# A change to a kernel

A Trainium2 kernel in Tile. Each change is traced through the code before it is run; then its result is given, and at the end why.

## The reference

~~~python
import math
import jax, jax.numpy as jnp
from jax import lax
import numpy as np
D_MODEL = 1024
BATCH = 1
SEQ = 1024
DEPTH = 2
N_MIXERS = 2
N_HEADS = 8
QK_HEAD_DIM = 128
V_HEAD_DIM = 128
KV_RANK = 256
IDX_HEADS = 8
IDX_HEAD_DIM = 64
TOPK_MAX = 256
Q_BLOCK = 128
A_IN = N_HEADS * QK_HEAD_DIM + KV_RANK + IDX_HEADS * IDX_HEAD_DIM + IDX_HEAD_DIM + IDX_HEADS
GMLP_HALF = 2 * D_MODEL
GMLP_GROUPS = 8
GMLP_GROUP_DIM = GMLP_HALF // GMLP_GROUPS
CHUNK = 128
D_FF = -(-8 * D_MODEL // (3 * 256)) * 256
N_MOD = 6
EPS = 1e-6
N_A = (DEPTH + 1) // 2
N_B = DEPTH // 2
kernel_name = 'hybrid_dsa_gmlp_swiglu_adaln'
def rmsnorm(x, g):
    xf = x.astype(jnp.float32)
    y = xf * lax.rsqrt(jnp.mean(xf * xf, axis=-1, keepdims=True) + EPS)
    return (y * g.astype(jnp.float32)).astype(x.dtype)
def layernorm(x, g, b):
    xf = x.astype(jnp.float32)
    mu = jnp.mean(xf, axis=-1, keepdims=True)
    xc = xf - mu
    var = jnp.mean(xc * xc, axis=-1, keepdims=True)
    return (xc * lax.rsqrt(var + EPS) * g.astype(jnp.float32) + b.astype(jnp.float32)).astype(x.dtype)
def modulate(h, shift, scale):
    return h * (1 + scale[:, None, :]) + shift[:, None, :]
def dsa_mixer(h, w_in, g_kv, g_kidx, b_kidx, w_uk, w_uv, w_o):
    B, T, _ = h.shape
    proj = h @ w_in
    o1 = N_HEADS * QK_HEAD_DIM
    o2 = o1 + KV_RANK
    o3 = o2 + IDX_HEADS * IDX_HEAD_DIM
    o4 = o3 + IDX_HEAD_DIM
    q = proj[..., :o1].reshape(B, T, N_HEADS, QK_HEAD_DIM)
    c_kv = rmsnorm(proj[..., o1:o2], g_kv)
    q_idx = proj[..., o2:o3].reshape(B, T, IDX_HEADS, IDX_HEAD_DIM)
    k_idx = layernorm(proj[..., o3:o4], g_kidx, b_kidx)
    w_idx = proj[..., o4:] * (IDX_HEADS ** -0.5 * IDX_HEAD_DIM ** -0.5)
    q_lat = jnp.einsum('bthd,hdr->bthr', q, w_uk) * (QK_HEAD_DIM ** -0.5)
    top_k = min(TOPK_MAX, T // 4)
    nb = T // Q_BLOCK
    key_pos = jnp.arange(T)
    def to_blocks(a):
        return a.reshape(B, nb, Q_BLOCK, *a.shape[2:]).swapaxes(0, 1)
    def block(args):
        qi_b, wi_b, ql_b, start = args
        q_pos = start + jnp.arange(Q_BLOCK)
        causal = key_pos[None, :] <= q_pos[:, None]
        logits = jnp.einsum('bqhd,bsd->bqhs', qi_b, k_idx).astype(jnp.float32)
        score = jnp.einsum('bqhs,bqh->bqs', jax.nn.relu(logits), wi_b.astype(jnp.float32))
        score = jnp.where(causal[None], score, -jnp.inf)
        _, idx = lax.top_k(score, top_k)
        valid = idx <= q_pos[None, :, None]
        c_sel = jax.vmap(lambda cb, ib: cb[ib])(c_kv, idx)
        att = jnp.einsum('bqhr,bqkr->bqhk', ql_b, c_sel).astype(jnp.float32)
        att = jnp.where(valid[:, :, None, :], att, -jnp.inf)
        p = jax.nn.softmax(att, axis=-1).astype(c_sel.dtype)
        return jnp.einsum('bqhk,bqkr->bqhr', p, c_sel)
    starts = jnp.arange(nb, dtype=jnp.int32) * Q_BLOCK
    o_lat = lax.map(block, (to_blocks(q_idx), to_blocks(w_idx), to_blocks(q_lat), starts))
    o_lat = o_lat.swapaxes(0, 1).reshape(B, T, N_HEADS, KV_RANK)
    o = jnp.einsum('bthr,hrd->bthd', o_lat, w_uv).reshape(B, T, N_HEADS * V_HEAD_DIM)
    return o @ w_o
def gmlp_mixer(h, w_in, ln_g, ln_b, w_s, b_s, w_out):
    B, T, _ = h.shape
    z = jax.nn.gelu(h @ w_in, approximate=False)
    u = z[..., :GMLP_HALF]
    v = layernorm(z[..., GMLP_HALF:], ln_g, ln_b)
    nc = T // CHUNK
    v = v.reshape(B, nc, CHUNK, GMLP_GROUPS, GMLP_GROUP_DIM)
    w_causal = w_s * jnp.tril(jnp.ones((CHUNK, CHUNK), dtype=w_s.dtype))
    mixed = jnp.einsum('gts,bcsge->bctge', w_causal, v) + b_s.T[:, :, None]
    y = u * mixed.reshape(B, T, GMLP_HALF)
    return y @ w_out
def swiglu(h, w_gate, w_up, w_down):
    return (jax.nn.silu(h @ w_gate) * (h @ w_up)) @ w_down
def setup_inputs(seed: int = 0) -> dict:
    key = jax.random.key(seed)
    ks = jax.random.split(key, 24)
    f32 = jnp.float32
    nrm = lambda k, shape, s: jax.random.normal(k, shape, f32) * s
    D = D_MODEL
    return {
        'x': nrm(ks[0], (BATCH, SEQ, D), 1.0),
        'c': nrm(ks[1], (BATCH, D), 1.0),
        'mod_w': nrm(ks[2], (DEPTH, D, N_MOD * D), 0.5 * D ** -0.5),
        'mod_b': nrm(ks[3], (DEPTH, N_MOD * D), 0.02),
        'norm_mix_g': 1.0 + nrm(ks[4], (DEPTH, D), 0.02),
        'norm_ffn_g': 1.0 + nrm(ks[5], (DEPTH, D), 0.02),
        'a_w_in': nrm(ks[6], (N_A, D, A_IN), D ** -0.5),
        'a_g_kv': 1.0 + nrm(ks[7], (N_A, KV_RANK), 0.02),
        'a_g_kidx': 1.0 + nrm(ks[8], (N_A, IDX_HEAD_DIM), 0.02),
        'a_b_kidx': nrm(ks[9], (N_A, IDX_HEAD_DIM), 0.02),
        'a_w_uk': nrm(ks[10], (N_A, N_HEADS, QK_HEAD_DIM, KV_RANK), QK_HEAD_DIM ** -0.5),
        'a_w_uv': nrm(ks[11], (N_A, N_HEADS, KV_RANK, V_HEAD_DIM), KV_RANK ** -0.5),
        'a_w_o': nrm(ks[12], (N_A, N_HEADS * V_HEAD_DIM, D), (N_HEADS * V_HEAD_DIM) ** -0.5),
        'b_w_in': nrm(ks[13], (N_B, D, 2 * GMLP_HALF), D ** -0.5),
        'b_ln_g': 1.0 + nrm(ks[14], (N_B, GMLP_HALF), 0.02),
        'b_ln_b': nrm(ks[15], (N_B, GMLP_HALF), 0.02),
        'b_w_s': nrm(ks[16], (N_B, GMLP_GROUPS, CHUNK, CHUNK), 0.5 * CHUNK ** -0.5),
        'b_b_s': 1.0 + nrm(ks[17], (N_B, GMLP_GROUPS, CHUNK), 0.1),
        'b_w_out': nrm(ks[18], (N_B, GMLP_HALF, D), GMLP_HALF ** -0.5),
        'ffn_w_gate': nrm(ks[19], (DEPTH, D, D_FF), D ** -0.5),
        'ffn_w_up': nrm(ks[20], (DEPTH, D, D_FF), D ** -0.5),
        'ffn_w_down': nrm(ks[21], (DEPTH, D_FF, D), D_FF ** -0.5),
        'final_g': 1.0 + nrm(ks[22], (D,), 0.02),
    }
def reference(x, c, mod_w, mod_b, norm_mix_g, norm_ffn_g, a_w_in, a_g_kv, a_g_kidx, a_b_kidx,
              a_w_uk, a_w_uv, a_w_o, b_w_in, b_ln_g, b_ln_b, b_w_s, b_b_s, b_w_out,
              ffn_w_gate, ffn_w_up, ffn_w_down, final_g):
    c_act = jax.nn.silu(c)
    for layer in range(DEPTH):
        mod = c_act @ mod_w[layer] + mod_b[layer]
        sh1, sc1, g1, sh2, sc2, g2 = jnp.split(mod, N_MOD, axis=-1)
        h = modulate(rmsnorm(x, norm_mix_g[layer]), sh1, sc1)
        j = layer // N_MIXERS
        if layer % N_MIXERS == 0:
            y = dsa_mixer(h, a_w_in[j], a_g_kv[j], a_g_kidx[j], a_b_kidx[j],
                          a_w_uk[j], a_w_uv[j], a_w_o[j])
        else:
            y = gmlp_mixer(h, b_w_in[j], b_ln_g[j], b_ln_b[j], b_w_s[j], b_b_s[j], b_w_out[j])
        x = x + g1[:, None, :] * y
        h = modulate(rmsnorm(x, norm_ffn_g[layer]), sh2, sc2)
        x = x + g2[:, None, :] * swiglu(h, ffn_w_gate[layer], ffn_w_up[layer], ffn_w_down[layer])
    return rmsnorm(x, final_g)
_drawn_inputs = setup_inputs
def setup_inputs(seed=0):
    import zlib
    import numpy as np
    out = dict(_drawn_inputs(seed))
    spreads = {}
    factors = {'norm_mix_g': 6.774,
     'norm_ffn_g': 6.822,
     'a_g_kv': 8.0,
     'a_g_kidx': 8.0,
     'a_b_kidx': 8.0,
     'b_ln_g': 47.854,
     'b_ln_b': 47.556,
     'final_g': 8.227,
     'b_b_s': 3.395}
    for name, (base, spread) in spreads.items():
        noise = np.random.default_rng([zlib.crc32(name.encode()), seed]).standard_normal(out[name].shape)
        drawn = base * np.exp(spread * noise) if base else spread * noise
        out[name] = __import__('jax').numpy.asarray(drawn.astype(out[name].dtype))
    for name, factor in factors.items():
        out[name] = (out[name] * factor).astype(out[name].dtype)
    return out
~~~

## The kernel

This version passes the check below. Parts that the changes do not touch are left out, as marked.

~~~python
from contextlib import ExitStack
import concourse.bass as bass
import concourse.tile as tile
from concourse import mybir
from concourse.masks import make_identity
from concourse._compat import with_exitstack
F32 = mybir.dt.float32
F32R = mybir.dt.float32r
BF16 = mybir.dt.bfloat16
I32 = mybir.dt.int32
I16 = mybir.dt.int16
AF = mybir.ActivationFunctionType
ALU = mybir.AluOpType
PSUM = bass.MemoryType.PSUM
DRAM = bass.MemoryType.DRAM
P = 128
D = 1024
T = 1024
KT = 8
CW = 512
NH = 8
NB = 8
TOPK = 256
FT = 22
GE = 16
EPS = 1e-6
NEG = -3.0e38
ATT_SCALE = 128 ** -0.5
IDX_SCALE = (8 ** -0.5) * (64 ** -0.5)
VSTEP = (1, 2)
SKEW = 4
SK1 = 3
SK0 = 2
V_MODB, V_NMIX, V_NFFN, V_FIN, V_GKV, V_LNG, V_LNB, V_N = 0, 96, 112, 128, 136, 138, 154, 170
@with_exitstack
def trunk(ctx, tc, xT, c, modT, vec, kgb, w_idx, w_a, wuk, wuv, wo, wg, wu, wd,
          bwu, bwv, bwo, bws, bbs, outT):
    nc = tc.nc
    PE, DVE, ACT, POOL, SP = nc.tensor, nc.vector, nc.scalar, nc.gpsimd, nc.sync
    cst = ctx.enter_context(tc.tile_pool(name="cst", bufs=1))
    pg = ctx.enter_context(tc.tile_pool(name="pg", bufs=37))
    wrp = ctx.enter_context(tc.tile_pool(name="wrp", bufs=2))
    wsp = ctx.enter_context(tc.tile_pool(name="wsp", bufs=8))
    tmp = ctx.enter_context(tc.tile_pool(name="tmp", bufs=4))
    sm = ctx.enter_context(tc.tile_pool(name="sm", bufs=4))
    psa = ctx.enter_context(tc.tile_pool(name="psa", bufs=4, space=PSUM))
    psb = ctx.enter_context(tc.tile_pool(name="psb", bufs=4, space=PSUM))
    drm = ctx.enter_context(tc.tile_pool(name="drm", bufs=1, space=DRAM))
    def page(name, dt=F32):
        return pg.tile([P, 1024], dt, name=name, tag="pg")
    def t2(name, dt=F32):
        return tmp.tile([P, CW], dt, name=name, tag="t2")
    def pa(name):
        return psa.tile([P, CW], F32, name=name, tag="pa")
    def pb(name):
        return psb.tile([P, CW], F32, name=name, tag="pb")
    def hl(name):
        t = pg.tile([P, 2, CW], F32R, name=name, tag="pg")
        return t[:, 0, :], t[:, 1, :]
    def f(ap):
        return ap.bitcast(F32)
    def split_w(src, n, name, pool=None, eng=None, rpool=None):
        pl_, tag = pool or (wsp, "ws")
        rp, rtag = rpool or (wrp, "wr")
        r = rp.tile([P, 1024], F32, name=name + "r", tag=rtag)
        SP.dma_start(r[:, :n], src)
        h = pl_.tile([P, 1024], F32R, name=name + "h", tag=tag)
        l = pl_.tile([P, 1024], F32R, name=name + "l", tag=tag)
        ACT.copy(h[:, :n], r[:, :n])
        (eng or DVE).tensor_sub(l[:, :n], r[:, :n], f(h[:, :n]))
        return h, l
    def kslices(hl, n, w=P):
        h, l = hl
        return [(h[:, k * w:(k + 1) * w], l[:, k * w:(k + 1) * w]) for k in range(n)]
    def mm3(ps, st, mv, first, last):
        sh, sl = st
        mh, ml = mv
        PE.matmul(ps, sh, mh, start=first, stop=False)
        PE.matmul(ps, sh, ml, start=False, stop=False)
        PE.matmul(ps, sl, mh, start=False, stop=last)
    def acc_mm(ps, sts, mvs):
        n = len(sts)
        for i in range(n):
            mm3(ps, sts[i], mvs[i], i == 0, i == n - 1)
    def evac(ps, hi, lo):
        ACT.copy(hi, ps)
        DVE.tensor_sub(lo, ps, f(hi))
    SUM_ENG = {1: POOL, 2: POOL, 5: DVE, 6: POOL, 7: POOL}
    LO_ENG = {1: DVE, 2: DVE, 3: DVE, 4: POOL, 5: DVE, 6: DVE, 7: POOL}
    UA_ENG = POOL
    ident = cst.tile([P, P], F32, name="ident")
    make_identity(nc, ident)
    ones = cst.tile([P, P], F32, name="ones")
    DVE.memset(ones, 1.0)
    V = cst.tile([P, V_N], F32, name="V")
# ... lines 96 to 100 left out
    modv = [cst.tile([P, 48], F32, name=f"modv{l}") for l in range(2)]
    asc = [[cst.tile([P, KT], F32, name=f"asc{l}{s}") for s in range(2)] for l in range(2)]
    def mod_dot(l, j, m=None):
        if m is None:
            m = wrp.tile([P, 1024], F32, name="md", tag="wr")
        SP.dma_start(m, modT[l, j])
        dot = sm.tile([P, 1], F32, name="dot")
        DVE.scalar_tensor_tensor(m, m, 1.0, cact, op0=ALU.mult, op1=ALU.mult, accum_out=dot)
        DVE.tensor_add(modv[l][:, j:j + 1], dot, V[:, V_MODB + 48 * l + j:V_MODB + 48 * l + j + 1])
    def mod_a(l, s, k):
        gcol = (V_NFFN if s else V_NMIX) + 8 * l + k
        j = 24 * s + 8 + k
        DVE.scalar_tensor_tensor(asc[l][s][:, k:k + 1], modv[l][:, j:j + 1], 1.0, V[:, gcol:gcol + 1],
                                 op0=ALU.add, op1=ALU.mult)
    def rsqrt_small(v, n):
        s = sm.tile([P, 8], F32, name="rs_s")
        ACT.activation(s[:, :n], v, AF.Sqrt)
        y0 = sm.tile([P, 8], F32, name="rs_y0")
        DVE.reciprocal(y0[:, :n], s[:, :n])
        t = sm.tile([P, 8], F32, name="rs_t")
        DVE.tensor_mul(t[:, :n], y0[:, :n], y0[:, :n])
        DVE.scalar_tensor_tensor(t[:, :n], t[:, :n], -0.5, v, op0=ALU.mult, op1=ALU.mult)
        y = sm.tile([P, 8], F32, name="rs_y")
        DVE.scalar_tensor_tensor(y[:, :n], t[:, :n], 1.5, y0[:, :n], op0=ALU.add, op1=ALU.mult)
        return y
    def rstd_bcast(xs, n_feat, acc=None, sqs=None, mid=None):
# ... lines 127 to 136 left out
        v = sm.tile([P, 8], F32, name="var")
# ... lines 138 to 143 left out
        dg = t2("dg")
        DVE.tensor_mul(dg.rearrange("p (b t) -> p b t", b=4), ident[:, None, :].to_broadcast([P, 4, P]),
                       y[:, :4, None].to_broadcast([P, 4, P]))
        rb = pb("rb")
        PE.matmul(rb, ones, dg, start=True, stop=True)
        return rb
    def norm_k(x, rb, a, sh, k):
        xr = t2("xr")
        DVE.tensor_mul(xr, x, rb)
        h = t2("hf")
        ACT.activation(h, xr, AF.Identity, scale=a[:, k:k + 1], bias=sh[:, k:k + 1])
        hi, lo = hl("h")
        ACT.copy(hi, h)
        (POOL if k % 2 else DVE).tensor_sub(lo, h, f(hi))
        return hi, lo
    def norm_chunk(xp, ch, a, sh):
        cs = slice(ch * CW, ch * CW + CW)
        rb = rstd_bcast([x[:, cs] for x in xp], D)
        return [norm_k(xp[k][:, cs], rb, a, sh, k) for k in range(KT)]
    x0 = [page("x0") for _ in range(KT)]
    for ch in range(2):
# ... lines 165 to 169 left out
    for ch in range(2):
        cs = slice(ch * CW, ch * CW + CW)
        ACT.copy(rbs[:, cs], rstd_bcast([x[:, cs] for x in x0], D, acc0[:, cs], [t[:, cs] for t in sq0]))
    def mod_first(k):
        mod_dot(0, 8 + k, page("md"))
        mod_dot(0, k, page("md"))
        mod_a(0, 0, k)
# ... lines 177 to 180 left out
    kwp = [psa.tile([P, CW], F32, name="kw_ps", tag="pa") for _ in range(2)]
# ... lines 182 to 185 left out
    def q_in(hlk, ch):
        return [t[:, Q0:] for t in hlk] if ch == 0 else hlk
    for k in range(KT):
        for ch in range(2):
# ... lines 190 to 193 left out
        for ch in range(2):
            mm3(kwp[ch][:72], wis[k], h0[ch][k], k == 0, k == KT - 1)
        for (i, ch), p in qip.items():
# ... lines 197 to 199 left out
    for ch in range(2):
# ... lines 201 to 203 left out
    def q_slot(h, ch):
        if ch == 0:
            return qiA[h // 4][:, (h % 4) * 256:(h % 4 + 1) * 256]
        return qiB[h // 2][:, (h % 2) * CW:(h % 2 + 1) * CW]
    def q_out(i, ch, p):
        n = CW if ch else CW - Q0
        q0, q1 = q_slot(2 * i, ch), q_slot(2 * i + 1, ch)
        ACT.copy(q0[0:64], p[0:64, :n])
        DVE.tensor_sub(q0[64:128], p[0:64, :n], f(q0[0:64]))
        ACT.copy(q1[64:128], p[64:128, :n])
        DVE.tensor_sub(q1[0:64], p[64:128, :n], f(q1[64:128]))
    for (i, ch), p in qip.items():
# ... lines 216 to 223 left out
    for ch in range(2):
# ... lines 225 to 228 left out
    gb = cst.tile([P, 2, 64], F32, name="gb")
    SP.dma_start(gb, kgb.to_broadcast([P, 128]).rearrange("p (a d) -> p a d", a=2))
    mv = cst.tile([P, NB, 2], F32, name="mv")
    for b in range(NB):
        st6 = sm.tile([P, 6], F32, name="st6")
        DVE.bn_stats(st6, kn[:, b, 0:64])
        DVE.bn_aggr(mv[:, b, :], st6)
    kv_ = sm.tile([P, NB], F32, name="kvar")
# ... lines 237 to 246 left out
    aw = cst.tile([P, NB, 8], F32, name="aw")
    sg = cst.tile([P, NB, 8], F32, name="sg")
# ... lines 249 to 252 left out
    for ch in range(2):
# ... lines 254 to 257 left out
    ckv = [(page("ch", F32R), page("cl", F32R)) for _ in range(2)]
    def ckv_chunk(ch):
        cs = slice(ch * CW, ch * CW + CW)
        craw = page("cr").rearrange("p (a t) -> p a t", a=2)
        for i in range(2):
            p = pb("c_ps")
            acc_mm(p, wc[i], h0[ch])
            ACT.copy(craw[:, i, :], p)
        rb = rstd_bcast([craw[:, i, :] for i in range(2)], 256)
        for i in range(2):
            cr = craw[:, i, :]
            DVE.scalar_tensor_tensor(cr, cr, V[:, V_GKV + i:V_GKV + i + 1], rb, op0=ALU.mult, op1=ALU.mult)
            ACT.copy(ckv[i][0][:, cs], cr)
            POOL.tensor_sub(ckv[i][1][:, cs], cr, f(ckv[i][0][:, cs]))
    ckv_chunk(0)
    blocks = list(range(2, NB))
    ng = len(blocks)
    groups = ((0, 1), (2, 3), (4, 5))
    sc, bias = {}, {}
    p24 = page("sc")
    sc[2], sc[4] = p24[:, :384], p24[:, 384:1024]
    for qb in (3, 5):
        sc[qb] = page("sc")[:, :(qb + 1) * P]
    for qb in (6, 7):
        sc[qb] = wsp.tile([P, 1024], F32, name="scw", tag="ws")[:, :(qb + 1) * P]
    for qbs in ((3, 2, 1, 0), (5, 4), (7, 6)):
        t = pg.tile([P, 2048], BF16, name="bias", tag="pg")
        o = 0
        for qb in qbs:
            bias[qb] = t[:, o:o + (qb + 1) * P]
            o += (qb + 1) * P
    for qb in range(2):
        n = (qb + 1) * P
        POOL.memset(bias[qb], 0.0)
        dgn = bias[qb][:, qb * P:n]
        POOL.affine_select(out=dgn, in_=dgn, compare_op=ALU.is_ge, fill=NEG, base=0,
                           pattern=[[-1, P]], channel_multiplier=1)
    def idx_scores(qb):
        n = (qb + 1) * P
        s_ = sc[qb]
        for s0 in range(0, n, CW):
            w = min(CW, n - s0)
            for h in range(8):
                p = pa("lg_ps")
                c0 = (qb - 4) * P if qb >= 4 else (qb - 2) * P
                q = q_slot(h, qb // 4)[:, c0:c0 + P]
                PE.matmul(p[:, :w], q, kiH[:, s0:s0 + w], start=True, stop=False)
                PE.matmul(p[:, :w], q, kiL[:, s0:s0 + w], start=False, stop=True)
                r = p
                ACT.activation(r[:, :w], p[:, :w], AF.Relu, scale=aw[:, qb, h:h + 1])
                if h == 0:
                    DVE.tensor_scalar(s_[:, s0:s0 + w], r[:, :w], sg[:, qb, 0:1], None, op0=ALU.mult)
                else:
                    DVE.scalar_tensor_tensor(s_[:, s0:s0 + w], r[:, :w], sg[:, qb, h:h + 1], s_[:, s0:s0 + w],
                                             op0=ALU.mult, op1=ALU.add)
        dgn = s_[:, qb * P:n]
        POOL.affine_select(out=dgn, in_=dgn, compare_op=ALU.is_ge, fill=NEG, base=0,
                           pattern=[[-1, P]], channel_multiplier=1)
    er = pg.tile([P, 2, 1024], BF16, name="er", tag="pg")
    cnt = cst.tile([P, ng], F32, name="cnt")
    sgn = cst.tile([P, ng], F32, name="sgn")
    nth = cst.tile([P, ng], F32, name="nth")
    cand = cst.tile([P, ng], I32, name="cand")
    rej = cst.tile([P, ng], I32, name="rej")
    need = cst.tile([P, ng], F32, name="need")
    lim = cst.tile([P, ng], F32, name="lim")
    for i, qb in enumerate(blocks):
        POOL.memset(lim[:, i:i + 1], float(2 * TOPK - (qb + 1) * P))
    def count_ge(i, th):
        DVE.tensor_scalar(bias[blocks[i]], sc[blocks[i]], th, None, op0=ALU.is_ge, op1=ALU.add,
                          accum_out=cnt[:, i:i + 1])
    def topk_high(g):
        gs = slice(g[0], g[-1] + 1)
        for i in g:
            count_ge(i, 0.0)
        DVE.tensor_scalar(cand[:, gs], cnt[:, gs], float(TOPK), -1.0, op0=ALU.is_lt, op1=ALU.mult)
        DVE.tensor_scalar(cand[:, gs], cand[:, gs], 1 << 30, None, op0=ALU.bitwise_xor)
        for bit in range(30, 15, -1):
            DVE.tensor_scalar(nth[:, gs], f(cand[:, gs]), -0.999999, -2.0 ** -125, op0=ALU.mult, op1=ALU.add)
            for i in g:
                hw = sc[blocks[i]].bitcast(BF16).rearrange("p (n u) -> p n u", u=2)[:, :, 1]
                ACT.activation(bias[blocks[i]], hw, AF.Sign, bias=nth[:, i:i + 1], scale=1.0,
                               accum_out=sgn[:, i:i + 1])
            DVE.tensor_tensor(rej[:, gs], sgn[:, gs], lim[:, gs], op=ALU.is_lt)
            DVE.tensor_scalar(rej[:, gs], rej[:, gs], float(1 << bit), None, op0=ALU.mult)
            DVE.scalar_tensor_tensor(cand[:, gs], rej[:, gs], 1 << (bit - 1), cand[:, gs],
                                     op0=ALU.bitwise_xor, op1=ALU.bitwise_xor)
    def topk_low(g):
        gs = slice(g[0], g[-1] + 1)
        for bit in range(15, -1, -1):
            for i in g:
                count_ge(i, f(cand[:, i:i + 1]))
            DVE.tensor_scalar(rej[:, gs], cnt[:, gs], float(TOPK), float(1 << bit), op0=ALU.is_lt, op1=ALU.mult)
            DVE.scalar_tensor_tensor(cand[:, gs], rej[:, gs], (1 << bit) >> 1, cand[:, gs],
                                     op0=ALU.bitwise_xor, op1=ALU.bitwise_xor)
        for i in g:
            qb = blocks[i]
            n = (qb + 1) * P
            th = f(cand[:, i:i + 1])
            e, rk = er[:, 0, :n], er[:, 1, :n].bitcast(I16)
            DVE.tensor_scalar(bias[qb], sc[qb], th, None, op0=ALU.is_gt, op1=ALU.add, accum_out=cnt[:, i:i + 1])
            DVE.tensor_scalar(need[:, i:i + 1], cnt[:, i:i + 1], -1.0, float(TOPK), op0=ALU.mult, op1=ALU.add)
            DVE.tensor_scalar(e, sc[qb], th, None, op0=ALU.is_equal)
            DVE.tensor_tensor_scan(rk, e, e, 0.0, op0=ALU.add, op1=ALU.bypass)
            DVE.scalar_tensor_tensor(e, rk, need[:, i:i + 1], e, op0=ALU.is_le, op1=ALU.mult)
            DVE.scalar_tensor_tensor(bias[qb], bias[qb], -1.0, e, op0=ALU.add, op1=ALU.add)
            ACT.activation(bias[qb], bias[qb], AF.Copy, scale=-NEG)
    q_d = drm.tile([NH, P, T], F32, name="q_d")
    o_d = drm.tile([NH, P, CW], F32, name="o_d")
    WQ = {}
    def q_load(h):
        if h < NH:
            WQ[h] = kslices(split_w(w_a[h], 1024, "wq", eng=POOL), KT)
    def q_proj(h):
        w = WQ[h]
        q = wsp.tile([P, 1024], F32, name="qT", tag="ws")
        for ch in range(2):
            p = pb("q_ps")
            acc_mm(p, w, h0[ch])
            ACT.copy(q[:, ch * CW:(ch + 1) * CW], p)
        SP.dma_start(q_d[h], q)
        q_load(h + 1)
    mod_q = [(0, j) for j in range(16, 48)] + [(1, j) for j in range(48)]
    def filler(n=3, pages=False):
        for _ in range(n):
            if mod_q:
                mod_dot(*mod_q.pop(0), page("md") if pages else None)
    q_load(0)
    for i in groups[0]:
        idx_scores(blocks[i])
    for i in groups[2]:
        idx_scores(blocks[i])
    ckv_chunk(1)
    for h in range(0, 1):
        q_proj(h)
    for i in groups[1]:
        idx_scores(blocks[i])
    for h in range(1, 8):
        q_proj(h)
    topk_high(groups[0])
    topk_high(groups[2])
    topk_low(groups[0])
    topk_high(groups[1])
    topk_low(groups[2])
    topk_low(groups[1])
    def split_pg(src, n, name):
        r = wrp.tile([P, 1024], F32, name=name + "r", tag="wr")
        SP.dma_start(r[:, :n], src)
        h, l = hl(name)
        ACT.copy(h[:, :n], r[:, :n])
        POOL.tensor_sub(l[:, :n], r[:, :n], f(h[:, :n]))
        return h, l
    K = [[None] * NH for _ in range(2)]
    VV = [[None] * 4 for _ in range(2)]
    def prep(h, ch):
        cs = slice(ch * CW, ch * CW + CW)
        hp = h // 2
        wk = kslices(split_pg(wuk[h], 256, "wk"), 2)
        K[ch][h] = kh, kl = hl("k")
        p = pa("k_ps")
        acc_mm(p, wk, [(a[:, cs], b[:, cs]) for a, b in ckv])
        evac(p, kh, kl)
        if h % 2 == 0:
            wv = kslices(split_pg(wuv[hp], 512, "wv"), 2, 256)
            VV[ch][hp] = vh, vl = page("vh", F32R), page("vl", F32R)
            for b2 in range(2):
                p = pa("v_ps")
                for s in range(2):
                    b = 4 * ch + 2 * b2 + s
                    acc_mm(p[:, s * 256:(s + 1) * 256],
                           [(hh[:, b * P:(b + 1) * P], ll[:, b * P:(b + 1) * P]) for hh, ll in ckv], wv)
                evac(p, vh[:, b2 * CW:(b2 + 1) * CW], vl[:, b2 * CW:(b2 + 1) * CW])
        q = t2("q")
        SP.dma_start(q, q_d[h, :, cs])
        qh, ql = hl("q")
        ACT.copy(qh, q)
        POOL.tensor_sub(ql, q, f(qh))
        return qh, ql
    def scores(h, ch, q, Sp):
        qh, ql = q
        for qs in range(4):
            qb = 4 * ch + qs
            n = (qb + 1) * P
            if n > CW or qs in (0, 3):
                S = wsp.tile([P, 1024], F32, name="S", tag="ws")
                off = 0
            else:
                off = qs * (qs + 1) // 2 * P
            S_ = S[:, off:off + n]
            Sp.append(S_)
            nm = sm.tile([P, 4], F32, name="nm")
            for ci, s0 in enumerate(range(0, n, CW)):
                w_ = min(CW, n - s0)
                kh, kl = K[ci][h]
                p = pa("s_ps")
                mm3(p[:, :w_], (qh[:, qs * P:(qs + 1) * P], ql[:, qs * P:(qs + 1) * P]),
                    (kh[:, :w_], kl[:, :w_]), True, True)
                DVE.tensor_tensor_reduce(S_[:, s0:s0 + w_], p[:, :w_], bias[qb][:, s0:s0 + w_], 1.0,
                                         (nm[:, 0:1] if ci else NEG), ALU.add, ALU.max,
                                         accum_out=nm[:, ci:ci + 1])
                lastc = ci
            DVE.tensor_scalar(nm[:, 2:3], nm[:, lastc:lastc + 1], -ATT_SCALE, None, op0=ALU.mult)
            den = sm.tile([P, 2], F32, name="den")
            ACT.activation(S_, S_, AF.Exp, bias=nm[:, 2:3], scale=ATT_SCALE, accum_out=den[:, 0:1])
            DVE.reciprocal(den[:, 1:2], den[:, 0:1])
            ACT.activation(S_, S_, AF.Copy, scale=den[:, 1:2])
            yield
    oB = []
    def values(h, ch, Sp):
        nsb = 4 * (ch + 1)
        po = pa("o_ps")
        for sb in range(nsb):
            q0 = max(0, sb - 4 * ch)
            p = pb("pt_ps")
            for qs in range(q0, 4):
                PE.transpose(p[:, qs * P:(qs + 1) * P], Sp[qs][:, sb * P:(sb + 1) * P], ident)
            c0 = q0 * P
            ph, pl = hl("pT")
            ACT.copy(ph[:, c0:], p[:, c0:])
            DVE.tensor_sub(pl[:, c0:], p[:, c0:], f(ph[:, c0:]))
            vo = (sb % 4) * 256 + (h % 2) * P
            vh, vl = VV[sb // 4][h // 2]
            mm3(po[:, c0:], (vh[:, vo:vo + P], vl[:, vo:vo + P]),
                (ph[:, c0:], pl[:, c0:]), sb == 0, sb == nsb - 1)
            yield
        if ch:
            oh, ol = hl("o")
            evac(po, oh, ol)
            oB.append((oh, ol))
        else:
            o = t2("o")
            ACT.copy(o, po)
            SP.dma_start(o_d[h], o)
    units = [(h, ch) for ch in range(2) for h in range(NH)]
    qs_ = {0: prep(*units[0])}
    Sps = {}
    def steps(g, n):
        for _ in range(n):
            next(g, None)
    for u in range(len(units) + 1):
        if u + 1 < len(units):
            qs_[u + 1] = prep(*units[u + 1])
        sg_ = vg_ = None
        if u < len(units):
            Sps[u] = []
            sg_ = scores(*units[u], qs_.pop(u), Sps[u])
        if u:
            vg_ = values(*units[u - 1], Sps.pop(u - 1))
        for _ in range(5):
            if vg_ is not None:
                steps(vg_, VSTEP[units[u - 1][1]])
            if sg_ is not None:
                steps(sg_, 1)
        if vg_ is not None:
            steps(vg_, 10)
        if u < len(units) and units[u][1]:
            filler(3)
    for k in range(KT):
        mod_a(0, 1, k)
    x1 = [page("x1") for _ in range(KT)]
    def residual(ps, xk, ch, gate, src=None):
        cs = slice(ch * CW, ch * CW + CW)
        DVE.scalar_tensor_tensor(xk[:, cs], ps, gate, (xk[:, cs] if src is None else src), op0=ALU.mult, op1=ALU.add)
    g_d = drm.tile([FT, P, T], F32, name="g_d")
    def mv_new():
        return {j: [] for j in range(1, 8)}
    def part(raw, op, other, eng, eng2):
        hi, lo = hl("mv")
        if op is None:
            s = raw
        else:
            s = t2("ms")
            eng.tensor_tensor(s, raw, other, op=op)
        ACT.copy(hi, s)
        eng2.tensor_sub(lo, s, f(hi))
        return hi, lo
    def norm_raw(x, rb, a, sh, k, h):
        xr = t2("xr")
        DVE.tensor_mul(xr, x, rb)
        ACT.activation(h, xr, AF.Identity, scale=a[:, k:k + 1], bias=sh[:, k:k + 1])
    def moving(xp, ch, a, sh, B, mid=None):
        cs = slice(ch * CW, ch * CW + CW)
        rb = rstd_bcast([x[:, cs] for x in xp], D, mid=mid)
# ... lines 541 to 560 left out
    x_d = [drm.tile([KT, P, T], F32, name="x_d") for _ in range(2)]
    def x_save(x, ch):
        cs = slice(ch * CW, ch * CW + CW)
        for k in range(KT):
            SP.dma_start(x_d[0][k, :, cs], x[k][:, cs])
    def ffn(l, x, B, pieces, filler):
        H = CW
        def load(i):
            r = []
            for src in (wg, wu):
                t = wrp.tile([P, 1024], F32, name="wgu", tag="wr")
                SP.dma_start(t, src[l, i])
                r += [t[:, :H], t[:, H:]]
            return r
        def combo(r, j, i):
# ... lines 576 to 578 left out
            t = wsp.tile([P, 2, H], F32R, name="wst", tag="ws")
            if o[1] is None:
                s = o[0]
            else:
                s = tmp.tile([P, H], F32, name="wsum", tag="wt", bufs=2)
# ... lines 584 to 587 left out
        def prod(ps, r, j, i):
            w = r[j] if isinstance(r, dict) else combo(r, j, i)
            for k in range(4):
                sh, sl = w[k]
                mh, ml = B[j][k]
                PE.matmul(ps, sh, mh, start=k == 0, stop=False)
                PE.matmul(ps, sh, ml, start=False, stop=False)
                PE.matmul(ps, sl, mh, start=False, stop=k == 3)
        def early(i, r, X):
            p4, p2 = pa("p4"), pa("p2")
            prod(p4, r, 4, i)
            ACT.copy(X[:, :CW], p4)
            prod(p2, r, 2, i)
            ACT.copy(X[:, CW:], p2)
            return X
        def late(i, r, X):
# ... lines 604 to 607 left out
            if X is None:
                X = early(i, r, page("uv"))
            Y = page("gu")
# ... lines 611 to 634 left out
        def pre(i):
            r = load(i)
            es[i] = {4: combo(r, 4, i), 2: combo(r, 2, i)}
# ... lines 638 to 651 left out
        def get(pi, i, ch):
            r = t2("ga")
            SP.dma_start(r, g_d[starts[pi] + i, :, ch * CW:(ch + 1) * CW])
            hi, lo = hl("act")
            ACT.copy(hi, r)
            (POOL if i % 2 else DVE).tensor_sub(lo, r, f(hi))
            return hi, lo
        act = {}
        todo = [(pi, i, ch) for pi, nf in enumerate(pieces) for ch in range(2) for i in range(nf)]
        def fetch(n):
            for _ in range(n):
                if todo:
                    k = todo.pop(0)
                    act[k] = get(*k)
# ... lines 666 to 683 left out
    PIECES = [6, 6, 5, 5]
    M0 = mv_new()
    for ch in range(2):
        if ch == 0:
            os_ = []
            for h in range(NH):
                o = t2("o")
                SP.dma_start(o, o_d[h])
                oh, ol = hl("o")
                ACT.copy(oh, o)
                POOL.tensor_sub(ol, o, f(oh))
                os_.append((oh, ol))
        else:
            os_ = oB
# ... lines 698 to 704 left out
        if ch:
# ... lines 706 to 710 left out
    for ch in F0:
# ... lines 712 to 718 left out
    z_d = drm.tile([NB, P, 2 * D], F32, name="z_d")
    st = cst.tile([P, NB, 4, 6], F32, name="zst")
# ... lines 721 to 733 left out
    zmv = cst.tile([P, NB, 2], F32, name="zmv")
    for b in range(NB):
        DVE.bn_aggr(zmv[:, b, :], st[:, b].rearrange("p a s -> p (a s)"))
    zv = sm.tile([P, NB], F32, name="zvar")
    DVE.tensor_scalar(zv, zmv[:, :, 1], EPS, None, op0=ALU.add)
    zr_ = rsqrt_small(zv, NB)
    zr = cst.tile([P, NB], F32, name="zr")
    DVE.tensor_copy(zr, zr_)
    M1 = mv_new()
    for g in range(8):
        ws3 = pg.tile([P, 8, P], F32, name="ws3", tag="pg")
        wc = sm.tile([P, 2, P], F32R, name="wc", bufs=2)
        SP.dma_start(ws3[:, 0, :], bws[:, g * P:(g + 1) * P])
        POOL.affine_select(out=ws3[:, 0, :], in_=ws3[:, 0, :], compare_op=ALU.is_ge, fill=0.0, base=0,
                           pattern=[[1, P]], channel_multiplier=-1)
# ... lines 749 to 811 left out
    for ch in F1:
        cs = slice(ch * CW, ch * CW + CW)
        rb = rstd_bcast([x[:, cs] for x in x1], D)
# ... lines 815 to 818 left out
def _layout(i):
    import numpy as np
    def ca(a):
        return np.ascontiguousarray(a)
    def wt(w, width=128):
        k, m = w.shape
        return ca(w.reshape(k // 128, 128, m // width, width).transpose(2, 1, 0, 3)).reshape(m // width, 128, -1)
    def cols(v):
        return np.reshape(v, (-1, 128)).T
# ... lines 828 to 855 left out
def kernel(**inputs):
# ... lines 857 to 861 left out
    args = [nc.dram_tensor(n, a.shape, mybir.dt.from_np(a.dtype), kind="ExternalInput").ap()
            for n, a in arrays.items()]
    args.append(nc.dram_tensor("outT", (8, 128, 1024), F32, kind="ExternalOutput").ap())
    with tile.TileContext(nc) as tc:
# ... lines 866 to 870 left out
~~~

## The check

Each version is built for the chip and then run in the instruction-level simulator with its race detector on. The run must end, and the outputs must be finite and agree with the reference within bounds. A version can fail by a data race, a semaphore race, a deadlock, NaN or inf, wrong values, a read of memory that it has not written, or a refusal by the build. The simulator fills memory that was never written with NaN and refuses most reads of bytes that still belong to an earlier tile. Tile gives a tile its slot at its first write; tiles of one tag take their slots in the order in which the code first writes them, while other ready work may be reordered; a deadlock over slots is found when the kernel is built.

## Change 1, to the kernel above

~~~diff
--- before.py
+++ after.py
@@ -27,7 +27,12 @@
 NEG = -3.0e38
 ATT_SCALE = 128 ** -0.5
 IDX_SCALE = (8 ** -0.5) * (64 ** -0.5)
-VSTEP = (1, 2)
+RG = {"w": 2, "k": 3, "k0": 2, "v": 2, "v0": 2, "q": 2, "pT": 5, "o": 2}
+TK = ((1, 0), (1, 1), (0, 0), (1, 2), (0, 1), (0, 2))
+EV = 0
+FIL = (0, 0, 2)
+LOW_ACT = (1, 3, 5)
+HIGH_DVE = (0,2,4)
 SKEW = 4
 SK1 = 3
 SK0 = 2
@@ -54,9 +59,9 @@
         return psa.tile([P, CW], F32, name=name, tag="pa")
     def pb(name):
         return psb.tile([P, CW], F32, name=name, tag="pb")
-    def hl(name):
+    def hl(name, full=False):
         t = pg.tile([P, 2, CW], F32R, name=name, tag="pg")
-        return t[:, 0, :], t[:, 1, :]
+        return (t[:, 0, :], t[:, 1, :], t) if full else (t[:, 0, :], t[:, 1, :])
     def f(ap):
         return ap.bitcast(F32)
     def split_w(src, n, name, pool=None, eng=None, rpool=None):
@@ -226,7 +231,7 @@
         for b in range(4):
             PE.transpose(p[:, b * 72:(b + 1) * 72], kw[:72, (ch * 4 + b) * P:(ch * 4 + b + 1) * P], ident[:72, :72])
         DVE.tensor_copy(knat[:, ch * 288:(ch + 1) * 288], p[:, :288])
-    gb = cst.tile([P, 2, 64], F32, name="gb")
+    gb = t2("gb")[:, :128].rearrange("p (a d) -> p a d", a=2)
     SP.dma_start(gb, kgb.to_broadcast([P, 128]).rearrange("p (a d) -> p a d", a=2))
     mv = cst.tile([P, NB, 2], F32, name="mv")
     for b in range(NB):
@@ -310,9 +315,7 @@
                 else:
                     DVE.scalar_tensor_tensor(s_[:, s0:s0 + w], r[:, :w], sg[:, qb, h:h + 1], s_[:, s0:s0 + w],
                                              op0=ALU.mult, op1=ALU.add)
-        dgn = s_[:, qb * P:n]
-        POOL.affine_select(out=dgn, in_=dgn, compare_op=ALU.is_ge, fill=NEG, base=0,
-                           pattern=[[-1, P]], channel_multiplier=1)
+        mask_diag(qb, NEG)
     er = pg.tile([P, 2, 1024], BF16, name="er", tag="pg")
     cnt = cst.tile([P, ng], F32, name="cnt")
     sgn = cst.tile([P, ng], F32, name="sgn")
@@ -321,9 +324,15 @@
     rej = cst.tile([P, ng], I32, name="rej")
     need = cst.tile([P, ng], F32, name="need")
     lim = cst.tile([P, ng], F32, name="lim")
+    liml = cst.tile([P, ng], F32, name="liml")
+    scl = cst.tile([P, ng], F32, name="scl")
+    thr = cst.tile([P, ng], F32, name="thr")
+    UNIT = 2.0 ** -22
+    EXPM = 0x7F800000
     for i, qb in enumerate(blocks):
-        POOL.memset(lim[:, i:i + 1], float(2 * TOPK - (qb + 1) * P))
-    def count_ge(i, th):
+        POOL.memset(lim[:, i:i + 1], float(TOPK if i in HIGH_DVE else 2 * TOPK - (qb + 1) * P))
+        POOL.memset(liml[:, i:i + 1], float((qb + 1) * P - (2 * TOPK if i in LOW_ACT else TOPK)))
+    def count_ge(i, th, cnt=cnt):
         DVE.tensor_scalar(bias[blocks[i]], sc[blocks[i]], th, None, op0=ALU.is_ge, op1=ALU.add,
                           accum_out=cnt[:, i:i + 1])
     def topk_high(g):
@@ -335,6 +344,9 @@
         for bit in range(30, 15, -1):
             DVE.tensor_scalar(nth[:, gs], f(cand[:, gs]), -0.999999, -2.0 ** -125, op0=ALU.mult, op1=ALU.add)
             for i in g:
+                if i in HIGH_DVE:
+                    count_ge(i, f(cand[:, i:i + 1]), sgn)
+                    continue
                 hw = sc[blocks[i]].bitcast(BF16).rearrange("p (n u) -> p n u", u=2)[:, :, 1]
                 ACT.activation(bias[blocks[i]], hw, AF.Sign, bias=nth[:, i:i + 1], scale=1.0,
                                accum_out=sgn[:, i:i + 1])
@@ -342,18 +354,40 @@
             DVE.tensor_scalar(rej[:, gs], rej[:, gs], float(1 << bit), None, op0=ALU.mult)
             DVE.scalar_tensor_tensor(cand[:, gs], rej[:, gs], 1 << (bit - 1), cand[:, gs],
                                      op0=ALU.bitwise_xor, op1=ALU.bitwise_xor)
+    def mask_diag(qb, fill):
+        dgn = sc[qb][:, qb * P:(qb + 1) * P]
+        POOL.affine_select(out=dgn, in_=dgn, compare_op=ALU.is_ge, fill=fill, base=0,
+                           pattern=[[-1, P]], channel_multiplier=1)
     def topk_low(g):
         gs = slice(g[0], g[-1] + 1)
+        hb = cand.bitcast(BF16).rearrange("p (n u) -> p n u", u=2)[:, gs, 1]
+        DVE.tensor_scalar(nth[:, gs], hb, -1.0, None, op0=ALU.mult)
+        DVE.tensor_scalar(rej[:, gs], nth.bitcast(I32)[:, gs], EXPM, EXPM, op0=ALU.bitwise_and, op1=ALU.bitwise_xor)
+        DVE.tensor_scalar(scl[:, gs], f(rej[:, gs]), 2.0 ** 100, None, op0=ALU.min)
+        DVE.tensor_mul(nth[:, gs], nth[:, gs], scl[:, gs])
+        DVE.tensor_scalar(thr[:, gs], cand[:, gs], 0.0, -65535.0 * UNIT, op0=ALU.is_lt, op1=ALU.mult)
+        DVE.tensor_scalar(thr[:, gs], thr[:, gs], 32767.5 * UNIT, None, op0=ALU.add)
+        for i in g:
+            s_ = sc[blocks[i]]
+            mask_diag(blocks[i], 0.0)
+            ACT.activation(s_, s_, AF.Identity, scale=scl[:, i:i + 1], bias=nth[:, i:i + 1])
+            mask_diag(blocks[i], -1.0)
         for bit in range(15, -1, -1):
             for i in g:
-                count_ge(i, f(cand[:, i:i + 1]))
-            DVE.tensor_scalar(rej[:, gs], cnt[:, gs], float(TOPK), float(1 << bit), op0=ALU.is_lt, op1=ALU.mult)
-            DVE.scalar_tensor_tensor(cand[:, gs], rej[:, gs], (1 << bit) >> 1, cand[:, gs],
-                                     op0=ALU.bitwise_xor, op1=ALU.bitwise_xor)
+                s_, th = sc[blocks[i]], thr[:, i:i + 1]
+                if i in LOW_ACT:
+                    ACT.activation(bias[blocks[i]], s_, AF.Sign, bias=th, scale=-1.0, accum_out=sgn[:, i:i + 1])
+                else:
+                    DVE.tensor_scalar(bias[blocks[i]], s_, th, None, op0=ALU.is_lt, op1=ALU.add,
+                                      accum_out=sgn[:, i:i + 1])
+            DVE.tensor_tensor(need[:, gs], sgn[:, gs], liml[:, gs], op=ALU.is_gt)
+            DVE.tensor_scalar(need[:, gs], need[:, gs], -float(1 << bit) * UNIT, float(1 << bit) * UNIT / 2,
+                              op0=ALU.mult, op1=ALU.add)
+            DVE.tensor_add(thr[:, gs], thr[:, gs], need[:, gs])
         for i in g:
             qb = blocks[i]
             n = (qb + 1) * P
-            th = f(cand[:, i:i + 1])
+            th = thr[:, i:i + 1]
             e, rk = er[:, 0, :n], er[:, 1, :n].bitcast(I16)
             DVE.tensor_scalar(bias[qb], sc[qb], th, None, op0=ALU.is_gt, op1=ALU.add, accum_out=cnt[:, i:i + 1])
             DVE.tensor_scalar(need[:, i:i + 1], cnt[:, i:i + 1], -1.0, float(TOPK), op0=ALU.mult, op1=ALU.add)
@@ -363,7 +397,9 @@
             DVE.scalar_tensor_tensor(bias[qb], bias[qb], -1.0, e, op0=ALU.add, op1=ALU.add)
             ACT.activation(bias[qb], bias[qb], AF.Copy, scale=-NEG)
     q_d = drm.tile([NH, P, T], F32, name="q_d")
-    o_d = drm.tile([NH, P, CW], F32, name="o_d")
+    o_d = drm.tile([2, NH, P, 2, CW], F32, name="o_d")
+    k_d = drm.tile([NH, P, 2, 768], F32, name="k_d")
+    v_d = drm.tile([NH // 2, P, 2, 1536], F32, name="v_d")
     WQ = {}
     def q_load(h):
         if h < NH:
@@ -383,60 +419,105 @@
             if mod_q:
                 mod_dot(*mod_q.pop(0), page("md") if pages else None)
     q_load(0)
-    for i in groups[0]:
-        idx_scores(blocks[i])
-    for i in groups[2]:
+    for i in groups[0] + groups[1]:
         idx_scores(blocks[i])
     ckv_chunk(1)
     for h in range(0, 1):
         q_proj(h)
-    for i in groups[1]:
+    for i in groups[2]:
         idx_scores(blocks[i])
     for h in range(1, 8):
         q_proj(h)
-    topk_high(groups[0])
-    topk_high(groups[2])
-    topk_low(groups[0])
-    topk_high(groups[1])
-    topk_low(groups[2])
-    topk_low(groups[1])
+    for w, g in TK:
+        (topk_high if w else topk_low)(groups[g])
+    rings = {}
+    def ring(name, n):
+        if name not in rings:
+            rings[name] = [[pg.tile([P, 2, CW], F32R, name="rg" + name, tag="pg") for _ in range(n)], 0]
+        r = rings[name]
+        t = r[0][r[1] % n]
+        r[1] += 1
+        return t[:, 0, :], t[:, 1, :], t
     def split_pg(src, n, name):
         r = wrp.tile([P, 1024], F32, name=name + "r", tag="wr")
         SP.dma_start(r[:, :n], src)
-        h, l = hl(name)
+        h, l, _ = ring("w", RG["w"])
         ACT.copy(h[:, :n], r[:, :n])
         POOL.tensor_sub(l[:, :n], r[:, :n], f(h[:, :n]))
         return h, l
-    K = [[None] * NH for _ in range(2)]
-    VV = [[None] * 4 for _ in range(2)]
-    def prep(h, ch):
-        cs = slice(ch * CW, ch * CW + CW)
+    K, VV = {}, {}
+    PASS = ((0, 4), (4, 2), (6, 2))
+    def flat(t):
+        return t.rearrange("p a t -> p (a t)")
+    def evac2(p, hi, lo):
+        if not EV:
+            return evac(p, hi, lo)
+        w = p.shape[-1]
+        r = t2("er")
+        ACT.copy(r[:, :w], p)
+        if EV == 1:
+            ACT.copy(hi, p)
+        else:
+            POOL.tensor_copy(hi, r[:, :w])
+        POOL.tensor_sub(lo, r[:, :w], f(hi))
+    def prep(h, ps_):
+        qb0, nq = PASS[ps_]
+        tw = nq * P
+        cs = slice(qb0 * P, qb0 * P + tw)
         hp = h // 2
         wk = kslices(split_pg(wuk[h], 256, "wk"), 2)
-        K[ch][h] = kh, kl = hl("k")
+        if ps_:
+            k0h, k0l, k0 = ring("k0", RG["k0"])
+            POOL.dma_start(k0, k_d[h, :, :, :CW])
+            K[0] = (k0h, k0l)
+        kh, kl, kt = ring("k", RG["k"])
+        o = (qb0 * P) % CW
+        if ps_ == 2:
+            POOL.dma_start(kt[:, :, :o], k_d[h, :, :, CW:CW + o])
         p = pa("k_ps")
-        acc_mm(p, wk, [(a[:, cs], b[:, cs]) for a, b in ckv])
-        evac(p, kh, kl)
+        acc_mm(p[:, :tw], wk, [(a[:, cs], b[:, cs]) for a, b in ckv])
+        evac2(p[:, :tw], kh[:, o:o + tw], kl[:, o:o + tw])
+        K[1 if ps_ else 0] = (kh, kl)
+        if ps_ < 2:
+            SP.dma_start(k_d[h, :, :, cs], f(kt[:, :, o:o + tw]))
+        kk = dict(K)
         if h % 2 == 0:
             wv = kslices(split_pg(wuv[hp], 512, "wv"), 2, 256)
-            VV[ch][hp] = vh, vl = page("vh", F32R), page("vl", F32R)
-            for b2 in range(2):
+            if ps_:
+                v0 = [flat(ring("v0", 2 * RG["v0"])[2]) for _ in range(2)]
+                for i in range(2):
+                    POOL.dma_start(v0[i], v_d[hp, :, i, :1024])
+                VV[0] = v0
+            vh, vl = [flat(ring("v", 2 * RG["v"])[2]) for _ in range(2)]
+            b0 = qb0 % 4
+            if ps_ == 2:
+                for i, t in enumerate((vh, vl)):
+                    POOL.dma_start(t[:, :b0 * 256], v_d[hp, :, i, 1024:1024 + b0 * 256])
+            for b2 in range(nq // 2):
                 p = pa("v_ps")
                 for s in range(2):
-                    b = 4 * ch + 2 * b2 + s
+                    b = qb0 + 2 * b2 + s
                     acc_mm(p[:, s * 256:(s + 1) * 256],
                            [(hh[:, b * P:(b + 1) * P], ll[:, b * P:(b + 1) * P]) for hh, ll in ckv], wv)
-                evac(p, vh[:, b2 * CW:(b2 + 1) * CW], vl[:, b2 * CW:(b2 + 1) * CW])
+                e0 = (b0 + 2 * b2) * 256
+                evac2(p, vh[:, e0:e0 + CW], vl[:, e0:e0 + CW])
+            VV[1 if ps_ else 0] = (vh, vl)
+            if ps_ < 2:
+                for i, t in enumerate((vh, vl)):
+                    SP.dma_start(v_d[hp, :, i, qb0 * 256:(qb0 + nq) * 256], f(t[:, b0 * 256:(b0 + nq) * 256]))
         q = t2("q")
-        SP.dma_start(q, q_d[h, :, cs])
-        qh, ql = hl("q")
-        ACT.copy(qh, q)
-        POOL.tensor_sub(ql, q, f(qh))
-        return qh, ql
-    def scores(h, ch, q, Sp):
+        SP.dma_start(q[:, :tw], q_d[h, :, cs])
+        qh, ql, _ = ring("q", RG["q"])
+        ACT.copy(qh[:, :tw], q[:, :tw])
+        POOL.tensor_sub(ql[:, :tw], q[:, :tw], f(qh[:, :tw]))
+        return (qh, ql), kk, dict(VV)
+    def scores(ps_, q, KK, Sp):
+        qb0, nq = PASS[ps_]
         qh, ql = q
-        for qs in range(4):
-            qb = 4 * ch + qs
+        den = sm.tile([P, 4], F32, name="den")
+        Sp.append(den)
+        for qs in range(nq):
+            qb = qb0 + qs
             n = (qb + 1) * P
             if n > CW or qs in (0, 3):
                 S = wsp.tile([P, 1024], F32, name="S", tag="ws")
@@ -448,7 +529,7 @@
             nm = sm.tile([P, 4], F32, name="nm")
             for ci, s0 in enumerate(range(0, n, CW)):
                 w_ = min(CW, n - s0)
-                kh, kl = K[ci][h]
+                kh, kl = KK[ci]
                 p = pa("s_ps")
                 mm3(p[:, :w_], (qh[:, qs * P:(qs + 1) * P], ql[:, qs * P:(qs + 1) * P]),
                     (kh[:, :w_], kl[:, :w_]), True, True)
@@ -457,64 +538,87 @@
                                          accum_out=nm[:, ci:ci + 1])
                 lastc = ci
             DVE.tensor_scalar(nm[:, 2:3], nm[:, lastc:lastc + 1], -ATT_SCALE, None, op0=ALU.mult)
-            den = sm.tile([P, 2], F32, name="den")
-            ACT.activation(S_, S_, AF.Exp, bias=nm[:, 2:3], scale=ATT_SCALE, accum_out=den[:, 0:1])
-            DVE.reciprocal(den[:, 1:2], den[:, 0:1])
-            ACT.activation(S_, S_, AF.Copy, scale=den[:, 1:2])
+            ACT.activation(S_, S_, AF.Exp, bias=nm[:, 2:3], scale=ATT_SCALE, accum_out=den[:, qs:qs + 1])
             yield
-    oB = []
-    def values(h, ch, Sp):
-        nsb = 4 * (ch + 1)
+    def values(h, ps_, VT, Sp):
+        qb0, nq = PASS[ps_]
+        tw = nq * P
+        per = CW // tw
+        nsb = qb0 + nq
+        den, Sp = Sp[0], Sp[1:]
+        rd = sm.tile([P, 4], F32, name="rd")
+        DVE.reciprocal(rd[:, :nq], den[:, :nq])
+        dg = tmp.tile([P, CW], F32, name="dgo", tag="wt", bufs=2)
+        POOL.tensor_mul(dg[:, :tw].rearrange("p (b t) -> p b t", b=nq), ident[:, None, :].to_broadcast([P, nq, P]),
+                        rd[:, :nq, None].to_broadcast([P, nq, P]))
         po = pa("o_ps")
-        for sb in range(nsb):
-            q0 = max(0, sb - 4 * ch)
+        for sg in range(0, nsb, per):
             p = pb("pt_ps")
-            for qs in range(q0, 4):
-                PE.transpose(p[:, qs * P:(qs + 1) * P], Sp[qs][:, sb * P:(sb + 1) * P], ident)
-            c0 = q0 * P
-            ph, pl = hl("pT")
-            ACT.copy(ph[:, c0:], p[:, c0:])
-            DVE.tensor_sub(pl[:, c0:], p[:, c0:], f(ph[:, c0:]))
-            vo = (sb % 4) * 256 + (h % 2) * P
-            vh, vl = VV[sb // 4][h // 2]
-            mm3(po[:, c0:], (vh[:, vo:vo + P], vl[:, vo:vo + P]),
-                (ph[:, c0:], pl[:, c0:]), sb == 0, sb == nsb - 1)
+            ph, pl, _ = ring("pT", RG["pT"])
+            rg = []
+            for j in range(per):
+                sb = sg + j
+                q0 = max(0, sb - qb0)
+                for qs in range(q0, nq):
+                    c = j * tw + qs * P
+                    PE.transpose(p[:, c:c + P], Sp[qs][:, sb * P:(sb + 1) * P], ident)
+                rg.append((j * tw + q0 * P, (j + 1) * tw))
+            cp = [(0, CW)] if per == 2 and rg[1][0] == tw else rg
+            for c0, c1 in cp:
+                ACT.copy(ph[:, c0:c1], p[:, c0:c1])
+                DVE.tensor_sub(pl[:, c0:c1], p[:, c0:c1], f(ph[:, c0:c1]))
+            for j in range(per):
+                sb = sg + j
+                c0, c1 = rg[j]
+                vo = (sb % 4) * 256 + (h % 2) * P
+                vh, vl = VT[sb // 4]
+                mm3(po[:, c0 - j * tw:tw], (vh[:, vo:vo + P], vl[:, vo:vo + P]),
+                    (ph[:, c0:c1], pl[:, c0:c1]), sb == 0, sb == nsb - 1)
             yield
-        if ch:
-            oh, ol = hl("o")
-            evac(po, oh, ol)
-            oB.append((oh, ol))
-        else:
-            o = t2("o")
-            ACT.copy(o, po)
-            SP.dma_start(o_d[h], o)
-    units = [(h, ch) for ch in range(2) for h in range(NH)]
-    qs_ = {0: prep(*units[0])}
-    Sps = {}
+        rb = pb("rdb")
+        PE.matmul(rb[:, :tw], ones, dg[:, :tw], start=True, stop=True)
+        o = t2("o")
+        ACT.copy(o[:, :tw], po[:, :tw])
+        DVE.tensor_mul(o[:, :tw], o[:, :tw], rb[:, :tw])
+        oh, ol, ot = ring("o", RG["o"])
+        ACT.copy(oh[:, :tw], o[:, :tw])
+        POOL.tensor_sub(ol[:, :tw], o[:, :tw], f(oh[:, :tw]))
+        c0 = qb0 * P % CW
+        SP.dma_start(o_d[qb0 // 4, h, :, :, c0:c0 + tw], f(ot[:, :, :tw]))
+    units = [(h, ps_) for ps_ in range(len(PASS)) for h in range(NH)]
+    pre_ = {0: prep(*units[0])}
+    Sps, VTs = {}, {}
     def steps(g, n):
         for _ in range(n):
             next(g, None)
     for u in range(len(units) + 1):
         if u + 1 < len(units):
-            qs_[u + 1] = prep(*units[u + 1])
+            pre_[u + 1] = prep(*units[u + 1])
         sg_ = vg_ = None
         if u < len(units):
             Sps[u] = []
-            sg_ = scores(*units[u], qs_.pop(u), Sps[u])
+            q, KK, VTs[u] = pre_.pop(u)
+            sg_ = scores(units[u][1], q, KK, Sps[u])
         if u:
-            vg_ = values(*units[u - 1], Sps.pop(u - 1))
+            vg_ = values(*units[u - 1], VTs.pop(u - 1), Sps.pop(u - 1))
         for _ in range(5):
             if vg_ is not None:
-                steps(vg_, VSTEP[units[u - 1][1]])
+                steps(vg_, 1)
             if sg_ is not None:
                 steps(sg_, 1)
         if vg_ is not None:
             steps(vg_, 10)
-        if u < len(units) and units[u][1]:
-            filler(3)
-    for k in range(KT):
-        mod_a(0, 1, k)
+        if u < len(units):
+            filler(FIL[units[u][1]], True)
+    o_in = [[], []]
+    def o_load(ch):
+        for h in range(NH):
+            oh, ol, ot = hl("o", True)
+            POOL.dma_start(ot, o_d[ch, h])
+            o_in[ch].append((oh, ol))
+    o_load(0)
     x1 = [page("x1") for _ in range(KT)]
+    o_load(1)
     def residual(ps, xk, ch, gate, src=None):
         cs = slice(ch * CW, ch * CW + CW)
         DVE.scalar_tensor_tensor(xk[:, cs], ps, gate, (xk[:, cs] if src is None else src), op0=ALU.mult, op1=ALU.add)
@@ -684,17 +788,7 @@
     PIECES = [6, 6, 5, 5]
     M0 = mv_new()
     for ch in range(2):
-        if ch == 0:
-            os_ = []
-            for h in range(NH):
-                o = t2("o")
-                SP.dma_start(o, o_d[h])
-                oh, ol = hl("o")
-                ACT.copy(oh, o)
-                POOL.tensor_sub(ol, o, f(oh))
-                os_.append((oh, ol))
-        else:
-            os_ = oB
+        os_ = o_in[ch]
         for m in range(KT):
             w = kslices(split_w(wo[m], 1024, "wo", eng=POOL), KT)
             xs = t2("xs")
@@ -702,6 +796,11 @@
             p = pa("y_ps")
             acc_mm(p, w, os_)
             residual(p, x1[m], ch, modv[0][:, 16 + m:17 + m], xs)
+            if ch == 0:
+                filler(1, True)
+        if ch == 0:
+            for k in range(KT):
+                mod_a(0, 1, k)
         if ch:
             F0 = ffn(0, x1, M0, PIECES, lambda: filler(3, True))
             next(F0)
@@ -862,7 +961,7 @@
     args = [nc.dram_tensor(n, a.shape, mybir.dt.from_np(a.dtype), kind="ExternalInput").ap()
             for n, a in arrays.items()]
     args.append(nc.dram_tensor("outT", (8, 128, 1024), F32, kind="ExternalOutput").ap())
-    with tile.TileContext(nc) as tc:
+    with tile.TileContext(nc, schedule_with_timeline_sim=True) as tc:
         trunk(tc, *args)
     r = run_bass_kernel_spmd(nc, [arrays], core_ids=[0])
     o = np.asarray(r.results[0]["outT"])
~~~

### Trace

1. Hunks in order.
 - Constants: RG, TK, EV, FIL, LOW_ACT and HIGH_DVE replace VSTEP.
 - `hl` can also return the whole tile.
 - `gb` moves from `cst` to tag t2.
 - `mask_diag` replaces the inline select; `liml`, `scl` and `thr` are new in `cst`.
 - `topk_high` counts on DVE for i in 0, 2, 4. `topk_low` searches a rescaled score.
 - `o_d` changes shape; `k_d` and `v_d` are new DRAM tiles.
 - Block and top-k order change. Rings on tag pg appear. Attention runs in three passes.
 - Softmax division moves after the value product. `o_load` replaces `oB` and the reload.
 - Fillers move, and so does `mod_a(0, 1, k)`. The TileContext gets a scheduling flag.

2. `gb` in t2. The tag has 4 slots and a slot is released after its last accessor, so a later t2 tile waits for it. The DMA writes all 128 columns. The readers are in lines 237-246, which are left out. `cst` shrinks by 512 B and gains three 24-byte tiles.

3. `mask_diag` is defined after `idx_scores`, but the first call comes later, so the name exists. `sc[qb][:, qb*P:(qb+1)*P]` is the old slice.

4. `topk_high`, DVE branch. `count_ge(i, f(cand...), sgn)` puts a count of >= into `sgn`. `lim` is TOPK for those columns, and rejection is sgn < 256. The ACT columns keep 512-n. In group (0,1), column 0 is a count and column 1 a sign sum, each with its own limit.

5. `topk_low`: does the rescaling keep the order exactly? After bit 16 the high half of `cand` is the chosen prefix, and the trial bit 15 lies in the low half, so `hb` is the prefix. For exponent field e, `rej` holds 255-e, so the scale is 2^(128-e) and the scaled prefix lies in [2,4). One fp32 step is then 2^-22, which is `UNIT`. The Trainium skill gives the ACT affine as one fused multiply-add; inside the bin the difference is exact.
 - Positive prefix: values are 0..65535 units and the first threshold is 32767.5, so s > thr means tail >= 32768.
 - Negative prefix: values are -65535..0 and the threshold starts at -32767.5, the same trial shifted.
 - Accept at bit 15 adds 16384; reject gives -32768+16384 = -16384. At bit 0 accept adds 0.5 and reject subtracts 0.5, so thr ends on an integer, the 256th value's tail.

6. Counts. DVE: #lt > n-256 means #ge < 256. ACT: Sign(thr-s) sums to lt-gt = n-2gt, and > n-512 means gt < 256. Half-integer thresholds meet no in-bin value. `liml` matches both.

7. Masked keys and zero prefixes. NEG times the scale could overflow, but `mask_diag(blocks[i], 0.0)` comes first. Afterwards -1.0 is filled, and the lowest threshold is about -0.0156, so masked keys are never selected. A row whose 256th score is exactly 0 gives hb = 0: rej becomes 0x7F800000, read as inf, and `ALU.min` with 2^100 makes it finite. Scores times 2^100 stay finite, every trial is rejected, thr ends at 0 and `is_equal` finds the ties. The inf exists only as an int32 pattern.

8. Operands there. `hb` is a stride-2 bf16 view, as `hw` was. The AND and XOR use int32 input, int32 output and an immediate exactly representable in fp32. `scl` and `nth` are per-partition fp32 columns. Legal.

9. Block order and tag ws. q_load(0) takes 2. By idx_scores(6), qT0 and wq1 are written; scw6 and scw7 add two. Steady state: 2 scw, 2 current wq, qT, 2 next wq, which is 7 of 8. `scw` reads end in `topk_low(groups[2])`, traced before attention's first S.

10. Rings: can prep(u+1) overwrite something traced later as a read? This is the real danger, since ring tiles are reused by hand and dependencies follow the traced order.
 - k, 3 tiles: at u=1, prep(2) writes tile 2 and scores(1) reads tile 1.
 - k0, 2 tiles: at u=9, prep(10) writes index 0 and scores(9) reads index 1.
 - q, 2 tiles: same alternation.
 - v, two pairs: at u=3, prep(4) writes pair 2 into pair 0's tiles; values(2) reads pair 1. Pair 0's last reader, values(1), was traced at u=2.
 - v0 has the same spacing.
 - w, pT and o tiles are read before their names come round again.
 - Pass boundary: prep(8) at u=7 changes K and VV, but scores(7) and values(6) hold `dict` copies.

11. Indices. Pass 1: cs 512:768, o=0, stores k_d 512:768 and v_d 1024:1536. Pass 2: o=256, loads k_d 512:768 into columns 0:256, computes 256:512; v loads 512 columns, e0=512. scores for qb 7 reads 512 columns, all written. qb 4 and 5 read 128 and 256. `o_d[1]` gets 0:256, then 256:512; `o_d[0]` gets 0:512. No gap before `o_load`.

12. DMAs. Stores go through `f(...)`, fp32 to fp32, on SP. Loads into F32R are casts, and the Trainium skill allows these only from GpSimd; all of them are `POOL.dma_start`. The stored values are already rounded. DRAM tiles are tracked as `q_d` was.

13. values. Pass 0: per=1, as before. Pass 1: groups (0,1), (2,3), (4,5). Last group: ranges (0,256) and (384,512), so `cp` stays split and columns 256:384, never transposed, are not copied. The output slice for j=1 is 128:256. The first product starts over 0:256, so the bank has one accumulation group. Two or four scores finish in five steps, so `Sp[1:]` is complete when values starts.

14. Normalization. ones^T times the diagonal gives 1/den of query t in every partition of column t. `POOL.tensor_mul` has only SBUF operands. `DVE.tensor_mul(o, o, rb)` has one PSUM operand. `den` is written in columns 0:nq and read there.

15. Slots of pg. Rings: 2+3+2+4+4+2+5+2 = 24. With ckv 4, bias 3 and cact 1 that is 32 of 37, and md pages use the rest. h0, er and sc are last read before. o_load then takes 16, x1 takes 8, md comes between and cact stays: 26. Entering ch 1, o_in[1] stands where oB stood. `moving` and `ffn` are left out.

16. Fillers. 8 units times 2 plus 8 is 24 entries, j=16..39. Gates 16..23 exist after 8. `mod_a` reads 32..39 after the last filler.

17. The scheduling flag changes order only within tracked dependencies; whether it tightens slots is not visible.

18. No fault found. The riskiest new access is the ring reuse across prep, scores and values; `return (qh, ql), kk, dict(VV)` with the ring depths closes it. Remaining risk is the unseen slot use and the new flag. The forecast is a pass.

Verdict before the run: it passes the check (chance of passing: 79 in 100).

### Result

The version produced NaN or inf.

~~~text
NonfiniteError: rej_932 has 1 nonfinite elements, 0.390625%
~~~

## Trying a fix

The message reports one nonfinite element in `rej_932`; 0.390625% is 1 of 256, which fits the two group columns over 128 partitions. The AND/XOR line of `topk_low`, new in this change, writes 255-e into the exponent bits of `rej[:, gs]`. A prefix with exponent field 0, likely a row whose 256th score is zero, leaves 0x7F800000. The next line reads it as `f(rej[:, gs])`, so inf is an fp32 operand before `ALU.min` can bound it. Step 7's claim that the inf exists only as an int32 pattern is false. The clamp must act before any fp32 view exists. As int32, 2^100 is 0x71800000 and all patterns are multiples of 2^23, hence exact in fp32 arithmetic; minimum in integers selects the same scale. Other printed bitcast reads do not use this complemented exponent.

~~~diff
--- before.py
+++ after.py
@@ -364,5 +364,5 @@
         DVE.tensor_scalar(nth[:, gs], hb, -1.0, None, op0=ALU.mult)
         DVE.tensor_scalar(rej[:, gs], nth.bitcast(I32)[:, gs], EXPM, EXPM, op0=ALU.bitwise_and, op1=ALU.bitwise_xor)
-        DVE.tensor_scalar(scl[:, gs], f(rej[:, gs]), 2.0 ** 100, None, op0=ALU.min)
+        DVE.tensor_scalar(scl.bitcast(I32)[:, gs], rej[:, gs], float(0x71800000), None, op0=ALU.min)
         DVE.tensor_mul(nth[:, gs], nth[:, gs], scl[:, gs])
         DVE.tensor_scalar(thr[:, gs], cand[:, gs], 0.0, -65535.0 * UNIT, op0=ALU.is_lt, op1=ALU.mult)
~~~

Both operands of the minimum are now int32, so the pattern 0x7F800000 never enters as a float, and `scl` holds at most 2^100 when read as fp32. Smaller patterns pass unchanged. No slot or instruction is added. The remaining risks are the integer immediate for `ALU.min` and a fault in the attention rings or the later phases, which the first run may not have reached. A pass is likelier than not. Chance of passing: 82 in 100.

The patched version passed the check.

The run confirms that taking the minimum over int32 patterns passes the check; which row held the zero prefix stays unshown, and the patched version was not run on a chip. "Both operands of the minimum are now int32" is false: `rej` and the output are, while the bound is the immediate `float(0x71800000)`, exact in fp32. The patch only quiets the check, and it gives up nothing of the change.

## Why change 1 failed

The deciding rule, shown by the message, is that the check objects to a nonfinite element a DVE instruction reads as a float, even if that instruction would bound it. Before the change `topk_low` compared scores with `f(cand[:, i:i + 1])` and complemented no exponent field, so a zero prefix gave a finite threshold. Positive floats order like their bits, so, given an ordinary minimum, a chip gets the same `scl`.

On a chip. Only the checker objects to this; by the code and the pages no harm to the result on a chip follows (not run).

The trace in hindsight. Step 7 went wrong. It traced the zero prefix to the right value, "rej becomes 0x7F800000, read as inf", then closed with "The inf exists only as an int32 pattern". That contradicts its own words: `f(ap)` is `ap.bitcast(F32)`, and `f(rej[:, gs])` is the operand of the very next instruction. The step assumed that a finite result after `ALU.min` was enough. The check's list names NaN or inf as a failure apart from wrong values. Together with the printed bitcast this pointed to the possible failure before the run, although the check's text asks for finite values only of the outputs. Whether a row of the test data reaches the zero prefix was not certain, but step 7 had already treated that row as possible.

Step 18's "No fault found" repeats the error and puts the risk on ring reuse. Step 5's scaled range and step size recount correctly for prefixes that the 2^100 cap does not touch.

To carry over. When a change builds a float from exponent bits and then reads it through a bitcast, work out the pattern for both ends of the exponent field, here the zero field; under this check an inf or NaN that a DVE instruction reads as a float fails even if that instruction clamps it.
